# Two-layer convolution, pooling and dilated-attention trunk with state and cache update

A Trainium2 kernel in raw Bass, and a series of changes to it. Each change is traced through the code, then its result is given.

The kernel runs two layers over 256 prompt positions and eight sample positions, with the activations kept transposed in `xT` and `hT`. Each engine has its own block: `sync` loads weights, states and gathered cache rows, `gpsimd` copies the caches to the outputs, and `tensor`, `scalar` and `vector` walk a common step list (`SCHEDULE`, or `ACT_SCHEDULE` on `scalar`). The buffer `kv` holds gathered keys, then gathered values, and as `x_tok` it also carries the input and output tokens. In the passing kernel `put_back_values` writes part of the gathered values from `kv` to `o_v_s`. Order comes from explicit semaphores; most have a per-layer total in `per` and thresholds from `nth(l, name, n)`.

## The inputs

The reference program's inputs, by name, type and shape:

~~~text
x_prompt: float32 [1, 256, 1024]
x_sample: float32 [8, 1, 1024]
state_conv: float32 [2, 8, 30, 384]
state_pool: float32 [2, 8, 15, 256]
cache_k_win: float32 [2, 8, 2048, 6, 64]
cache_v_win: float32 [2, 8, 2048, 6, 64]
norm_g: float32 [2, 1024]
w_in: float32 [2, 1024, 3200]
conv_w: float32 [2, 31, 384]
conv_b: float32 [2, 384]
ln_g: float32 [2, 384]
ln_b: float32 [2, 384]
pool_w: float32 [2, 4, 64, 64]
pool_scale: float32 [2, 256]
q_norm_g: float32 [2, 64]
k_norm_g: float32 [2, 64]
w_out: float32 [2, 1024, 1024]
~~~

## The kernel

This version passes the check below. Parts that the changes do not touch are left out, as marked.

~~~python
from contextlib import ExitStack
import numpy as np
import concourse.bass as bass
from concourse import mybir
F32 = mybir.dt.float32
ALU = mybir.AluOpType
ACT = mybir.ActivationFunctionType
AX = mybir.AxisListType
P = 128
DEPTH, D_MODEL, SEQ, NS, PAST = 2, 1024, 256, 8, 2048
C_CONV, C_POOL, C_ATT, HD = 384, 256, 384, 64
NH = C_ATT // HD
CONV_W, POOL_BUF, POOL_WINDOWS = 31, 15, (2, 4, 8, 16)
DILATIONS, KEYS = (1, 4, 16), 128
EPS = 1e-6
D_IN = 3 * C_CONV + 2 * C_POOL + 4 * C_ATT
T = SEQ + NS
KD = D_MODEL // P
CT, PT_, AT = C_CONV // P, C_POOL // P, C_ATT // P
TAIL = CONV_W - 1
PER_S = P // NS
PAIRS = NS // 2
SAMPLE_ORDER = [s + PAIRS * e for s in range(PAIRS) for e in range(2)]
SCALE = float(HD) ** -0.5
MASKED = -1e30
GATHER = []
# ... lines 27 to 31 left out
SLOTS = sum(g[2] for g in GATHER)
NEW = SLOTS
SCORE_CUTS = [(a, a + 4) for a in range(0, SLOTS, 4)]
COL = {}
# ... lines 36 to 40 left out
ROW_CW = 0
ROW_PS = CONV_W * CT
HALVED = ROW_PS + PT_
ROW_CB = HALVED
ROW_LG = ROW_CB + CT
ROW_LB = ROW_LG + CT
ROW_NG = ROW_LB + CT
ROW_QN = ROW_NG + KD
ROW_KN = ROW_QN + 1
ROWS = ROW_KN + 1
PROJ = []
# ... lines 52 to 60 left out
NPROJ = len(PROJ)
PIDX = {(g, t): n for n, (g, t, _, _) in enumerate(PROJ)}
GATES = [(g, t) for g, t, _, _ in PROJ if g in ("a_glu", "a_gate", "c_gate", "b_gate")]
GATE_USED = {"a_glu": "u_ok", "c_gate": "sig_c_ok", "a_gate": "sig_a_ok", "b_gate": "sig_b_ok"}
NGATES = len(GATES)
TANH_SET, LOG_SET = "exp_and_others", "natural_log_exp_and_others"
RING = 3
NRING = NPROJ + KD
assert NRING % RING == 0
CONV_TAPS = CONV_W * CT
# ... lines 71 to 73 left out
SV_CUTS = [(0, 8), (8, 16), (16, SLOTS + 1)]
# ... lines 75 to 87 left out
}
def taps_of(counts, done):
    left, out = list(counts), []
    while sum(left):
        t = max(range(CT), key=lambda i: (left[i] > 0, not (out and out[-1][1] == i), left[i]))
        out.append((done[t], t))
        done[t] += 1
        left[t] -= 1
    return out
SCHEDULE = ["par", "rms"]
TAPS = []
# ... lines 99 to 112 left out
TR = {}
# ... lines 114 to 117 left out
NTR = len(TR)
ST = {}
for _s in SCHEDULE:
    if _s in ("rms", "ln1", "ln2") or (isinstance(_s, tuple) and _s[0] == "norm"):
        ST[_s] = len(ST)
NST = len(ST)
NRT = 2 * AT + PT_
TABLE_BEFORE = {("proj", 0): TANH_SET, ("norm", 0): LOG_SET, ("proj", PIDX[("c_gate", 0)]): TANH_SET,
                "ln2": LOG_SET, ("proj", PIDX[("b_gate", 0)]): TANH_SET, ("wout", 0): LOG_SET}
assert set(TABLE_BEFORE) <= set(SCHEDULE)
ACT_SCHEDULE = [_s for _s in SCHEDULE if _s != "ln2"]
ACT_SCHEDULE.insert(ACT_SCHEDULE.index(("proj", PIDX[("b_gate", 0)])), "ln2")
PIECE_ROWS = 3
HALF_ROWS = 1008
FAR_LO, FAR_STEP = GATHER[1][0], GATHER[1][1]
EVEN_ROWS = (FAR_LO - 1) // (16 * PIECE_ROWS) * 16 * PIECE_ROWS
ODD_PIECES = (FAR_LO - 1 - EVEN_ROWS) // PIECE_ROWS * PIECE_ROWS
COPIES = [("k", s, a, a + HALF_ROWS) for s in range(NS) for a in (0, HALF_ROWS)]
COPIES += [("v", s, a, b) for s in range(NS) for a, b in ((0, 768), (768, EVEN_ROWS), (FAR_LO, GATHER[0][0]))]
IN_FLIGHT = 16
assert DEPTH * len(COPIES) % IN_FLIGHT == 0
XROUNDS = 5
def sample_rows(s):
    first = 2 * PER_S * (s // 2) + s % 2
    return slice(first, first + 2 * PER_S - 1, 2)
def multiplicity(off):
    return sum((off >= 0) & (off % d == 0) & (off <= d * KEYS) for d in DILATIONS)
def constants():
    f = np.float32
    half = HD // 2
    inv = np.power(f(10000.0), -np.arange(half, dtype=f) / f(half)).astype(f)
    pos = np.concatenate([np.arange(SEQ), np.full(NS, PAST)]).astype(f)
    ang = (pos[None, :] * inv[:, None]).astype(f)
    part = np.arange(P)
# ... lines 152 to 155 left out
    for m in range(P):
        rot[m + half if m % HD < half else m - half, m] = -1.0 if m % HD < half else 1.0
    def log_of(c):
        return np.where(c > 0, np.log(np.maximum(c, 1)), MASKED).astype(f)
    i, j = part[:, None], np.arange(SEQ)[None, :]
# ... lines 161 to 178 left out
def trunk_program(nc, ins, const, const_at, outs):
    (y_prompt, y_sample, o_conv_p, o_pool_p, o_k_p, o_v_p, o_conv_s, o_pool_s, o_k_s, o_v_s) = outs
    with ExitStack() as ctx:
        def sb(name, shape):
            return ctx.enter_context(nc.sbuf_tensor(name, shape, F32))
        def bank(name):
            return ctx.enter_context(nc.psum_tensor(name, [P, 512], F32))
        def sem(name):
            return ctx.enter_context(nc.semaphore(name))
        cst = sb("cst", [P, const.shape[1]])
        C = {name: cst[:, a:b] for name, (a, b) in const_at.items()}
        ones = sb("ones", [P, P])
        w0 = sb("w0", [P, KD, 3 * C_CONV])
        w1 = sb("w1", [P, KD, 3 * C_ATT])
        wbuf = {"w0": w0, "w1": w1}
        kv = sb("kv", [P, SLOTS, C_ATT])
        x_tok = kv[:, :, :].rearrange("p a b -> p (a b)")
        xT = sb("xT", [P, KD, T])
        hT = sb("hT", [P, KD, T])
        mix = sb("mix", [P, KD, T])
        prow = sb("prow", [ROWS, P])
        par = sb("par", [P, ROWS])
# ... lines 201 to 216 left out
        kvb = sb("kvb", [P, 2, C_ATT])
        rep = sb("rep", [P, AT, P])
        prod = flat[:, 0:C_ATT]
        ssc = sb("ssc", [P, SLOTS + 1, NH])
        spr = sb("spr", [P, SLOTS + 1, NH])
        spm = sb("spm", [P, (SLOTS + 1) * NH, NS])
        spsum = sb("spsum", [P, NH * NS])
        srl = sb("srl", [NH * NS, 1])
        so = sb("so", [P, C_ATT])
        mx = sb("mx", [P, 4, 32])
        mx2 = sb("mx2", [P, 2])
        u_ext = sb("u_ext", [P, CT, TAIL + SEQ])
        u_smp = sb("u_smp", [P, CT, NS, CONV_W])
        uw = flat[:, 0:NS * CONV_W].rearrange("p (s w) -> p s w", s=NS)
        yc = sb("yc", [P, CT, T])
        sig_a, sig_b, sig_c = mix[:, 0:CT, :], mix[:, CT:CT + PT_, :], mix[:, CT + PT_:KD, :]
        ex = sb("ex", [P, 2, T])
        p_ext = sb("p_ext", [P, PT_, POOL_BUF + SEQ])
# ... lines 235 to 246 left out
        t_conv_s = sb("t_conv_s", [NS, C_CONV])
        t_pool_p = sb("t_pool_p", [POOL_BUF, C_POOL])
        t_pool_s = sb("t_pool_s", [NS, C_POOL])
        pj = [bank(f"pj{i}") for i in range(RING)]
        ps = bank("ps")
        prt = bank("prt")
        psc = bank("psc")
        ptr = bank("ptr")
        po = bank("po")
        per = {}
        S = {}
        for name, n in dict(
                par_in=10 * 16, st_in=2 * 16, pw_in=4 * 16, q_in=16, v_w_in=16, b_in=16, c_in=16,
                a_val_in=16, a_gate_in=16, a_in=16, wo_in=16, k_in=3 * NS * 16, v_in=3 * NS * 16,
                v_near_out=NS * 16, v_far_out=NS * 16, v_out=16, k_out=16, new_out=4 * 16, tail_out=4 * 16, state_out=2 * 16,
                pj_full=NRING, pj_free0=NRING // RING, pj_free1=NRING // RING, pj_free2=NRING // RING,
                tr_full=NTR, tr_free=NTR, st_full=NST, st_free=NST, rt_full=NRT, rt_free=NRT,
                sc_full=NH + 1, sc_free=NH + 1, o_full=NH, o_free=AT,
                xsq=KD, r_h_ok=1, h_ok=KD, qk_raw=2 * AT, qk_r=2 * AT, qk_ok=2 * AT,
                v_raw=AT, rep_ok=3, sig_ok=NGATES, u_ok=CT, sig_c_ok=AT, sig_a_ok=CT, sig_b_ok=PT_,
                nmax_ok=NH, p_raw=NH, p_ok=NH, kprod_ok=len(SCORE_CUTS), ks_used=len(SCORE_CUTS), ssub=1, sexp=1, spm_ok=1, so_ok=1,
                conv_ok=CONV_TAPS, yc_ok=1,
                ysq=1, rstd_ok=1, z_ok=1, ztanh=1, b_val_ok=PT_, pd_ok=1,
                mix_a=1, mix_b=PT_, mix_c=AT, mix_s=1, xT_ok=KD).items():
            S[name] = sem(name)
            per[name] = n
        early_in, const_in, x_in = sem("early_in"), sem("const_in"), sem("x_in")
        squared, diagonal_ok = sem("squared"), sem("diagonal_ok")
        bulk_out, y_out = sem("bulk_out"), sem("y_out")
        copy_out = [sem(f"copy_out{i}") for i in range(IN_FLIGHT)]
        zeroed, x_turned, x_copied = sem("zeroed"), sem("x_turned"), sem("x_copied")
        y_turned, y_copied = sem("y_turned"), sem("y_copied")
        dve_done = sem("dve_done")
        block = ctx.enter_context(nc.Block())
        START = ("pj_free0", "pj_free1", "pj_free2", "tr_free", "rt_free", "sc_free", "o_free")
        first = {name: 1 for name in START}
        def nth(l, name, n):
            return l * per[name] + n + first.get(name, 0)
        cache = {"k": ins["cache_k_win"], "v": ins["cache_v_win"]}
        @block.sync
        def _(sp):
            def one(name, l):
                return ins[name][bass.ds(l, 1)]
            def gather(kind, l, name, used=None):
                at = 0
                for lo, d, n in GATHER:
                    if used is not None:
                        last = next(i for i, (a, b) in enumerate(SCORE_CUTS) if b >= at + n)
                        sp.wait_ge(S[used], nth(l, used, last + 1))
                    for s in SAMPLE_ORDER:
                        rows = one(f"cache_{kind}_win", l)[:, s, lo:lo + d * n * PER_S]
                        rows = rows.rearrange("o (a b e) h d -> (o a) b e (h d)", a=PER_S, e=d)[:, :, 0, :]
                        sp.dma_start(kv[sample_rows(s), at:at + n, :], rows).then_inc(S[name], 16)
                    at += n
            def put_back_values(l):
                out = o_v_s[bass.ds(l, 1)]
                at = 0
                for (lo, d, n), name in zip(GATHER, ("v_near_out", "v_far_out")):
                    for s in SAMPLE_ORDER:
                        rows = out[:, s, lo - 1:lo - 1 + d * n * PER_S]
                        rows = rows.rearrange("o (a b e) h d -> (o a) b e (h d)", a=PER_S, e=d)[:, :, 0, :]
                        sp.dma_start(rows, kv[sample_rows(s), at:at + n, :]).then_inc(S[name], 16)
                    at += n
            def weights(l, buf, at, w_name, c0, n, name):
                sp.dma_start(buf[:, :, at:at + n],
                             one(w_name, l)[:, :, c0:c0 + n].rearrange("o (k p) n -> p (o k) n", p=P))\
                    .then_inc(S[name], 16)
            def params(l):
                sp.wait_ge(S["tr_full"], nth(l - 1, "tr_full", TR["par"] + 1))
                for r0, name, pat in ((ROW_CW, "conv_w", "o w (t c) -> (o w t) c"), (ROW_CB, "conv_b", "o (t c) -> (o t) c"),
                                      (ROW_LG, "ln_g", "o (t c) -> (o t) c"), (ROW_LB, "ln_b", "o (t c) -> (o t) c"),
                                      (ROW_PS, "pool_scale", "o (t c) -> (o t) c"), (ROW_NG, "norm_g", "o (t c) -> (o t) c")):
                    src = one(name, l).rearrange(pat, c=P)
                    sp.dma_start(prow[r0:r0 + src.shape[0], :], src).then_inc(S["par_in"], 16)
                for r0, name in ((ROW_QN, "q_norm_g"), (ROW_KN, "k_norm_g")):
                    for h in range(2):
                        sp.dma_start(prow[r0:r0 + 1, h * HD:(h + 1) * HD], one(name, l)).then_inc(S["par_in"], 16)
            def states(l):
                sp.wait_ge(S["tr_full"], nth(l - 1, "tr_full", TR["st1"] + 1))
                sp.dma_start(st_conv[:, :, :], one("state_conv", l).rearrange("o (r s) w c -> (o s w) r c", r=2)
                             ).then_inc(S["st_in"], 16)
                sp.dma_start(st_pool[:, :], one("state_pool", l).rearrange("o s w c -> (o s w) c")).then_inc(S["st_in"], 16)
            early = const_at["eps"][1]
            sp.dma_start(x_tok[:, 0:2 * D_MODEL].rearrange("p (r d) -> p r d", r=2),
                         ins["x_prompt"].rearrange("b (r p) d -> p (b r) d", p=P)).then_inc(x_in, 16)
            sp.dma_start(x_tok[0:NS, 2 * D_MODEL:3 * D_MODEL],
                         ins["x_sample"].rearrange("s t d -> (s t) d")).then_inc(x_in, 16)
            sp.dma_start(cst[:, 0:early], const[:, 0:early]).then_inc(early_in, 16)
            weights(0, w0, 0, "w_in", COL["a_val"], 2 * C_CONV, "a_val_in")
            sp.dma_start(cst[:, early:], const[:, early:]).then_inc(const_in, 16)
            for l in range(DEPTH):
# ... lines 338 to 343 left out
                if l > 0:
                    sp.wait_ge(S["rt_full"], nth(l, "rt_full", 0))
                for g in range(len(POOL_WINDOWS)):
                    r = 64 * (g % 2)
                    sp.dma_start(pw[r:r + 64, g // 2, r:r + 64], one("pool_w", l)[:, g].rearrange("o c d -> (o c) d"))\
                        .then_inc(S["pw_in"], 16)
                sp.wait_ge(x_copied, XROUNDS)
                if l > 0:
                    sp.wait_ge(S["sc_full"], nth(l - 1, "sc_full", NH + 1))
                    for name in ("v_near_out", "v_far_out"):
                        sp.wait_ge(S[name], nth(l - 1, name, per[name]))
                gather("k", l, "k_in")
                sp.wait_ge(S["pj_full"], nth(l, "pj_full", PIDX[("a_gate", CT - 1)] + 1))
                weights(l, w0, 0, "w_in", COL["b_val"], 2 * C_POOL, "b_in")
                gather("v", l, "v_in", "ks_used")
                for name, out, keep in (("state_conv", o_conv_s, TAIL - 1), ("state_pool", o_pool_s, POOL_BUF - 1)):
                    sp.dma_start(out[bass.ds(l, 1), :, 0:keep].rearrange("o s w c -> (o s) (w c)"),
                                 one(name, l)[:, :, 1:keep + 1].rearrange("o s w c -> (o s) (w c)"))\
                        .then_inc(S["state_out"], 16)
                if l < DEPTH - 1:
                    params(l + 1)
                    states(l + 1)
                sp.wait_ge(S["v_in"], nth(l, "v_in", per["v_in"]))
                put_back_values(l)
            for r in range(2):
                sp.wait_ge(y_copied, 2 * r + 2)
                sp.dma_start(y_prompt.rearrange("b (r p) d -> r p (b d)", p=P)[r], x_tok[:, r * D_MODEL:(r + 1) * D_MODEL]).then_inc(y_out, 16)
            sp.wait_ge(y_copied, XROUNDS)
            sp.dma_start(y_sample.rearrange("s t d -> (s t) d"), x_tok[0:NS, 2 * D_MODEL:3 * D_MODEL]).then_inc(y_out, 16)
            sp.wait_ge(bulk_out, 16 * 3)
            for i in range(IN_FLIGHT):
                sp.wait_ge(copy_out[i], 16 * DEPTH * len(COPIES) // IN_FLIGHT)
            for name in ("v_near_out", "v_far_out", "v_out", "k_out", "new_out", "tail_out", "state_out"):
                sp.wait_ge(S[name], DEPTH * per[name])
            sp.wait_ge(y_out, 48)
        @block.gpsimd
        def _(pool):
            for name in START:
                pool.sem_inc(S[name], 1)
            pool.wait_ge(x_in, 32)
            for l in reversed(range(DEPTH)):
                for i, (kind, s, a, b) in enumerate(COPIES):
                    n = (DEPTH - 1 - l) * len(COPIES) + i
                    cache, out = (ins["cache_k_win"], o_k_s) if kind == "k" else (ins["cache_v_win"], o_v_s)
                    if a < FAR_LO or kind == "k":
                        dst = out[l, s, a:b].rearrange("(c e r) h d -> c e (r h d)", c=16, r=PIECE_ROWS)
                        src = cache[l, s, a + 1:b + 1].rearrange("(c e r) h d -> c e (r h d)", c=16, r=PIECE_ROWS)
                    else:
                        dst = out[l, s, a:b].rearrange("(c e f) h d -> c e (f h d)", c=16, f=FAR_STEP)[:, :, 0:PIECE_ROWS * C_ATT]
                        src = cache[l, s, a:b].rearrange("(c e f) h d -> c e (f h d)", c=16, f=FAR_STEP)[:, :, C_ATT:FAR_STEP * C_ATT]
                    pool.dma_start(dst, src, max_dma_last_dim=PIECE_ROWS * C_ATT * 4).then_inc(copy_out[n % IN_FLIGHT], 16)
            cache, out = (t.rearrange("l s t h d -> (l s) (t h d)") for t in (ins["cache_k_win"], o_k_s))
            pool.dma_start(out[:, 2 * HALF_ROWS * C_ATT:(PAST - 1) * C_ATT],
                           cache[:, (2 * HALF_ROWS + 1) * C_ATT:]).then_inc(bulk_out, 16)
            cache, out = (t.rearrange("l s t h d -> (l s) (t h d)") for t in (ins["cache_v_win"], o_v_s))
            for a, b in ((EVEN_ROWS, EVEN_ROWS + ODD_PIECES), (EVEN_ROWS + ODD_PIECES, FAR_LO - 1)):
                pool.dma_start(out[:, a * C_ATT:b * C_ATT], cache[:, (a + 1) * C_ATT:(b + 1) * C_ATT],
                               max_dma_last_dim=PIECE_ROWS * C_ATT * 4).then_inc(bulk_out, 16)
        @block.tensor
        def _(pe):
            def turn(out, in_, rows):
                return nc.tensor.transpose(out, in_, C["ident"][0:rows, 0:rows])
            pe.wait_ge(early_in, 16)
            pe.wait_ge(x_in, 32)
            for u in range(XROUNDS):
                if u >= 2:
                    pe.wait_ge(x_copied, u - 1)
                out = (psc, po)[u % 2]
                if u < 4:
                    r, k0 = u // 2, 4 * (u % 2)
# ... lines 414 to 420 left out
                last.then_inc(x_turned, 1)
            def sum_squares(k):
                return nc.tensor.matmul(ps[:, 0:T], ones[:, :], hT[:, k, :], start=(k == 0), stop=(k == KD - 1))
            pe.wait_ge(diagonal_ok, 1)
            nc.tensor.matmul(ps[:, 0:P], ones[:, :], diagonal[:, 0:P], start=True, stop=True)
            nc.tensor.matmul(ps[:, P:SEQ], ones[:, :], diagonal[:, P:SEQ], start=True, stop=True)
            nc.tensor.matmul(ps[:, SEQ:T], ones[0:NS, :], diagonal[0:NS, SEQ:T], start=True, stop=True).then_inc(S["st_full"], 1)
            for l in range(DEPTH):
                def tr_use(step):
                    pe.wait_ge(S["tr_free"], nth(l, "tr_free", TR[step]))
                for step in SCHEDULE:
                    kind = step[0] if isinstance(step, tuple) else step
                    if kind == "par":
                        pe.wait_ge(S["par_in"], nth(l, "par_in", per["par_in"]))
                        tr_use(step)
                        turn(ptr[:, 0:ROWS], prow[:, :], ROWS).then_inc(S["tr_full"], 1)
                    elif kind == "st0":
                        pe.wait_ge(S["st_in"], nth(l, "st_in", per["st_in"]))
                        tr_use(step)
                        for t in range(2):
# ... lines 441 to 473 left out
                    elif kind == "norm":
# ... lines 475 to 478 left out
                        pe.wait_ge(S["st_free"], nth(l, "st_free", ST[step]))
                        nc.tensor.matmul(ps[:, 0:T], C["heads"], sq[:, i % 2, :], start=True, stop=True).then_inc(S["st_full"], 1)
                        pe.wait_ge(S["rt_free"], nth(l, "rt_free", i))
                        nc.tensor.matmul(prt[:, 0:T], C["rot"], qg[:, i % 2, :], start=True, stop=True).then_inc(S["rt_full"], 1)
                    elif kind in ("vtok", "ktok"):
                        j = step[1]
# ... lines 485 to 528 left out
                    elif kind == "spv":
                        a, b = SV_CUTS[step[1]]
                        if a == 0:
                            pe.wait_ge(S["sc_free"], nth(l, "sc_free", NH))
                            pe.wait_ge(S["spm_ok"], nth(l, "spm_ok", 1))
                            pe.wait_ge(S["tr_free"], nth(l, "tr_free", TR["vb"] + 1))
                            pe.wait_ge(S["v_in"], nth(l, "v_in", per["v_in"]))
                        for j in range(a, b):
                            v = kv[:, j, :] if j < NEW else kvb[:, 1, :]
# ... lines 538 to 548 left out
                    elif kind == "poolw":
                        t = step[1]
                        if t == 0:
                            pe.wait_ge(S["pd_ok"], nth(l, "pd_ok", 1))
                            pe.wait_ge(S["pw_in"], nth(l, "pw_in", per["pw_in"]))
                        pe.wait_ge(S["rt_free"], nth(l, "rt_free", 2 * AT + t))
                        nc.tensor.matmul(prt[:, 0:T], pw[:, t, :], pd[:, t, :], start=True, stop=True).then_inc(S["rt_full"], 1)
                    elif kind == "conv_p":
                        pe.wait_ge(S["u_ok"], nth(l, "u_ok", CT))
# ... lines 558 to 585 left out
                    elif kind == "wout":
# ... lines 587 to 604 left out
                        if m >= 1:
                            pe.wait_ge(S["xsq"], nth(l, "xsq", m))
                            sum_squares(m - 1)
                        if m == KD - 1:
                            pe.wait_ge(S["xsq"], nth(l, "xsq", KD))
                            sum_squares(m).then_inc(S["st_full"], 1)
            pe.wait_ge(S["xT_ok"], nth(DEPTH - 1, "xT_ok", KD))
            for u in range(XROUNDS):
                if u >= 2:
# ... lines 614 to 627 left out
        def _(act):
            A = nc.scalar.activation
# ... lines 630 to 635 left out
            for r0, name in ((ROW_QN, "q_norm_g"), (ROW_KN, "k_norm_g")):
                for h in range(2):
                    act.dma_start(prow[r0:r0 + 1, h * HD:(h + 1) * HD], ins[name][bass.ds(0, 1)]).then_inc(S["par_in"], 16)
            act.wait_ge(x_in, 32)
            act.wait_ge(early_in, 16)
            unused = hT[:, :, :].rearrange("p k c -> p (k c)")
# ... lines 642 to 646 left out
            act.wait_ge(squared, 1)
            def weights(l, buf, at, w_name, c0, n, name):
                act.dma_start(buf[:, :, at:at + n],
                              ins[w_name][bass.ds(l, 1)][:, :, c0:c0 + n].rearrange("o (k p) n -> p (o k) n", p=P))\
                    .then_inc(S[name], 16)
            act.dma_start(st_conv[:, :, :], ins["state_conv"][bass.ds(0, 1)].rearrange("o (r s) w c -> (o s w) r c", r=2)
                          ).then_inc(S["st_in"], 16)
            act.dma_start(st_pool[:, :], ins["state_pool"][bass.ds(0, 1)].rearrange("o s w c -> (o s w) c")).then_inc(S["st_in"], 16)
            act.wait_ge(S["a_val_in"], 16)
            weights(0, w1, 0, "w_in", COL["q"], 3 * C_ATT, "q_in")
            for l in range(DEPTH):
                def rsqrt_of(dst, src, scale, free_n, ok_sem, n):
                    A(dst, src, ACT.Ln, scale=scale, bias=C["eps"]).then_inc(S["st_free"], 1)
                    act.wait_ge(S["st_free"], nth(l, "st_free", free_n))
                    A(dst, dst, ACT.Exp, scale=-0.5).then_inc(S[ok_sem], 1)
                    act.wait_ge(S[ok_sem], nth(l, ok_sem, n))
                for step in ACT_SCHEDULE:
                    kind = step[0] if isinstance(step, tuple) else step
                    if step in TABLE_BEFORE:
                        nc.scalar.preload_act_table_set(TABLE_BEFORE[step])
# ... lines 667 to 723 left out
                    elif kind in ("vtok", "ktok"):
                        j = step[1]
                        tok, out, name = (v_tok, o_v_p, "v_out") if kind == "vtok" else (k_tok, o_k_p, "k_out")
                        if j == 0 and l > 0:
                            act.wait_ge(S[name], l * per[name])
                        act.wait_ge(S["tr_full"], nth(l, "tr_full", TR[step] + 1))
                        nc.scalar.copy(tok[:, j, :], ptr[:, 0:C_ATT]).then_inc(S["tr_free"], 1)
# ... lines 731 to 751 left out
                    elif kind in ("kb", "vb"):
                        j = 0 if kind == "kb" else 1
                        if kind == "kb" and l > 0:
                            act.wait_ge(S["new_out"], l * per["new_out"])
                        act.wait_ge(S["tr_full"], nth(l, "tr_full", TR[step] + 1))
                        nc.scalar.copy(kvb[:, j, :], ptr[:, 0:C_ATT]).then_inc(S["tr_free"], 1)
                        act.wait_ge(S["tr_free"], nth(l, "tr_free", TR[step] + 1))
                        out = (o_k_s, o_v_s)[j]
                        for r in range(2):
                            act.dma_start(out[bass.ds(l, 1), r:NS:2, PAST - 1].rearrange("l s h d -> (l s) (h d)"),
                                          kvb[r:P:2 * PER_S, j, :]).then_inc(S["new_out"], 16)
                    elif kind == "pnorm":
                        h = step[1]
# ... lines 765 to 781 left out
                    elif kind in ("conv_p", "conv_s", "pool_ps"):
                        if kind == "conv_p" and l > 0:
                            act.wait_ge(S["tail_out"], l * per["tail_out"])
                        copies = {"conv_p": ((t_conv_p, ptr[0:TAIL, 0:C_CONV], o_conv_p, None),),
                                  "conv_s": ((t_conv_s, ptr[0:NS, 0:C_CONV], o_conv_s, TAIL - 1),),
# ... lines 787 to 793 left out
                        for dst, _, out, row in copies:
                            o = out[bass.ds(l, 1)].rearrange("l b w c -> (l b w) c") if row is None else \
                                out[bass.ds(l, 1), :, row].rearrange("l s c -> (l s) c")
                            act.dma_start(o, dst[:, :]).then_inc(S["tail_out"], 16)
                    elif kind == "ln1":
                        act.wait_ge(S["yc_ok"], nth(l, "yc_ok", 1))
# ... lines 800 to 808 left out
                    elif kind == "wout":
                        m = step[1]
                        act.wait_ge(S["xT_ok"], nth(l, "xT_ok", m + 1))
                        A(hT[:, m, :], xT[:, m, :], ACT.Square).then_inc(S["xsq"], 1)
                        if l + 1 < DEPTH and m == 5:
                            act.wait_ge(S["pj_full"], nth(l, "pj_full", NPROJ + 6))
                            weights(l + 1, w1, 0, "w_in", COL["q"], 2 * C_ATT, "q_in")
                        if l + 1 < DEPTH and m == KD - 1:
                            act.wait_ge(S["pj_full"], nth(l, "pj_full", NRING))
                            weights(l + 1, w1, 2 * C_ATT, "w_in", COL["v"], C_ATT, "v_w_in")
                        if m == KD - 1:
                            act.wait_ge(S["xsq"], nth(l, "xsq", KD))
            for name in ("v_near_out", "v_far_out"):
                act.wait_ge(S[name], DEPTH * per[name])
            for u in range(XROUNDS):
                act.wait_ge(y_turned, u + 1)
                src = (psc, po)[u % 2]
                r, k0 = u // 2, 4 * (u % 2)
                if u < 4:
                    nc.scalar.copy(x_tok[:, r * D_MODEL + k0 * P:r * D_MODEL + (k0 + 4) * P], src[:, :]).then_inc(y_copied, 1)
                else:
                    nc.scalar.copy(x_tok[0:NS, 2 * D_MODEL:2 * D_MODEL + 512], src[0:NS, :])
                    nc.scalar.copy(x_tok[0:NS, 2 * D_MODEL + 512:3 * D_MODEL], ptr[0:NS, :]).then_inc(y_copied, 1)
        @block.vector
        def _(dve):
            V = nc.vector
# ... lines 835 to 847 left out
            for u in range(XROUNDS):
# ... lines 849 to 854 left out
                else:
                    V.tensor_copy(xT[:, :, SEQ:T], src[:, 0:KD * NS].rearrange("p (k c) -> p k c", k=KD)).then_inc(x_copied, 1)
            dve.wait_ge(x_copied, XROUNDS)
            for l in range(DEPTH):
                chain = [0]
                def link(ins):
                    chain[0] += 1
                    ins.then_inc(dve_done, 1)
                    dve.wait_ge(dve_done, l * DVE_LINKS + chain[0])
                def sigmoid(group, t):
                    e = GATES.index((group, t))
                    dve.wait_ge(S["sig_ok"], nth(l, "sig_ok", e + 1))
                    return ex[:, e % 2, :]
                for step in SCHEDULE:
# ... lines 869 to 874 left out
                    elif kind == "rms":
                        dve.wait_ge(S["r_h_ok"], nth(l, "r_h_ok", 1))
                        for k in range(KD):
                            V.scalar_tensor_tensor(out=hT[:, k, :], in0=xT[:, k, :], scalar=par[:, ROW_NG + k:ROW_NG + k + 1],
                                                   in1=r_h[:, :], op0=ALU.mult, op1=ALU.mult).then_inc(S["h_ok"], 1)
                        dve.wait_ge(S["h_ok"], nth(l, "h_ok", KD))
                    elif kind == "norm":
                        i = step[1]
# ... lines 883 to 886 left out
                        dve.wait_ge(S["rt_full"], nth(l, "rt_full", i + 1))
                        V.tensor_tensor(ropes[:, :], prt[:, 0:T], C["sin"], ALU.mult).then_inc(S["rt_free"], 1)
                        dve.wait_ge(S["rt_free"], nth(l, "rt_free", i + 1))
                        link(V.tensor_tensor(roped[:, :], roped[:, :], ropes[:, :], ALU.add))
# ... lines 891 to 946 left out
                    elif kind == "sscore":
                        i = step[1]
                        a, b = SCORE_CUTS[i]
                        if i == 0:
                            dve.wait_ge(S["k_in"], nth(l, "k_in", per["k_in"]))
                            dve.wait_ge(S["tr_free"], nth(l, "tr_free", TR["qb"] + 1))
                        V.tensor_tensor(kv[:, a:b, :], kv[:, a:b, :], qb[:, None, :].to_broadcast([P, b - a, C_ATT]),
# ... lines 954 to 981 left out
                    elif step == ("spv", len(SV_CUTS) - 1):
                        dve.wait_ge(S["sc_full"], nth(l, "sc_full", NH + 1))
                        rows = NH * NS
                        link(V.reciprocal(srl[:, :], psc[0:rows, C_ATT:C_ATT + 1]))
                        V.tensor_scalar(so[0:rows, :], psc[0:rows, 0:C_ATT], srl[:, :], None, ALU.mult).then_inc(S["so_ok"], 1)
                        dve.wait_ge(S["so_ok"], nth(l, "so_ok", 1))
                        dve.sem_inc(S["sc_free"], 1)
# ... lines 989 to 1017 left out
                    elif kind == "pool":
                        dve.wait_ge(S["b_val_ok"], nth(l, "b_val_ok", PT_))
                        L = POOL_BUF + SEQ
# ... lines 1021 to 1071 left out
                    elif kind == "wout":
# ... lines 1073 to 1077 left out
                        dve.sem_inc(S[f"pj_free{n % RING}"], 1)
                assert chain[0] == DVE_LINKS, chain[0]
DVE_LINKS = 40
_INS = ["x_prompt", "x_sample", "state_conv", "state_pool", "cache_k_win", "cache_v_win", "norm_g", "w_in", "conv_w",
        "conv_b", "ln_g", "ln_b", "pool_w", "pool_scale", "q_norm_g", "k_norm_g", "w_out"]
_OUTS = [(1, SEQ, D_MODEL), (NS, 1, D_MODEL), (DEPTH, 1, TAIL, C_CONV), (DEPTH, 1, POOL_BUF, C_POOL),
         (DEPTH, 1, SEQ, NH, HD), (DEPTH, 1, SEQ, NH, HD), (DEPTH, NS, TAIL, C_CONV), (DEPTH, NS, POOL_BUF, C_POOL),
         (DEPTH, NS, PAST, NH, HD), (DEPTH, NS, PAST, NH, HD)]
def kernel(**inputs):
    import concourse.bacc as bacc
    from concourse.bass_utils import run_bass_kernel_spmd as run
    nc = bacc.Bacc("TRN2", target_bir_lowering=False, num_devices=1, dynamic_dma_scratch_size=4096)
    arrays, ins = {}, {}
    for name in _INS:
        a = np.ascontiguousarray(inputs[name])
        arrays[f"in_{name}"] = a
        ins[name] = nc.dram_tensor(f"in_{name}", a.shape, F32, kind="ExternalInput").ap()
    at, table = constants()
    arrays["in_const"] = table
    const = nc.dram_tensor("in_const", table.shape, F32, kind="ExternalInput").ap()
    outs = [nc.dram_tensor(f"out_{i}", s, F32, kind="ExternalOutput").ap() for i, s in enumerate(_OUTS)]
    trunk_program(nc, ins, const, at, outs)
    r = run(nc, [arrays], core_ids=[0])
    return tuple(r.results[0][f"out_{i}"] for i in range(len(_OUTS)))
~~~

## The check

Each version is built for the chip and then run in the instruction-level simulator with its race detector on. The run must end, and the outputs must be finite and agree with the reference within bounds. A version can fail by a data race (a PSUM bank conflict among them), a semaphore race, a deadlock, NaN or inf, wrong values, a read of memory that it has not written, or a refusal by the build. The simulator fills memory that was never written with NaN and refuses most reads of bytes that still belong to an earlier tile.

## Change 1, to the kernel above

This one passes the check and is taken as given; a later change starts from it.

~~~diff
--- before.py
+++ after.py
@@ -350,8 +350,6 @@
                 sp.wait_ge(x_copied, XROUNDS)
                 if l > 0:
                     sp.wait_ge(S["sc_full"], nth(l - 1, "sc_full", NH + 1))
-                    for name in ("v_near_out", "v_far_out"):
-                        sp.wait_ge(S[name], nth(l - 1, name, per[name]))
                 gather("k", l, "k_in")
                 sp.wait_ge(S["pj_full"], nth(l, "pj_full", PIDX[("a_gate", CT - 1)] + 1))
                 weights(l, w0, 0, "w_in", COL["b_val"], 2 * C_POOL, "b_in")
~~~

## Change 2, on top of change 1

This one passes the check and is taken as given; some later changes start from it.

~~~diff
--- before.py
+++ after.py
@@ -127,15 +127,9 @@
 assert set(TABLE_BEFORE) <= set(SCHEDULE)
 ACT_SCHEDULE = [_s for _s in SCHEDULE if _s != "ln2"]
 ACT_SCHEDULE.insert(ACT_SCHEDULE.index(("proj", PIDX[("b_gate", 0)])), "ln2")
-PIECE_ROWS = 3
-HALF_ROWS = 1008
-FAR_LO, FAR_STEP = GATHER[1][0], GATHER[1][1]
-EVEN_ROWS = (FAR_LO - 1) // (16 * PIECE_ROWS) * 16 * PIECE_ROWS
-ODD_PIECES = (FAR_LO - 1 - EVEN_ROWS) // PIECE_ROWS * PIECE_ROWS
-COPIES = [("k", s, a, a + HALF_ROWS) for s in range(NS) for a in (0, HALF_ROWS)]
-COPIES += [("v", s, a, b) for s in range(NS) for a, b in ((0, 768), (768, EVEN_ROWS), (FAR_LO, GATHER[0][0]))]
-IN_FLIGHT = 16
-assert DEPTH * len(COPIES) % IN_FLIGHT == 0
+HALF_ROWS, PIECE_ROWS = 1008, 3
+HALVES = [(kind, s, h) for kind in ("k", "v") for s in range(NS) for h in range(2)]
+BULK_DMAS = DEPTH * len(HALVES) + 2
 XROUNDS = 5
 def sample_rows(s):
     first = 2 * PER_S * (s // 2) + s % 2
@@ -258,7 +252,7 @@
         for name, n in dict(
                 par_in=10 * 16, st_in=2 * 16, pw_in=4 * 16, q_in=16, v_w_in=16, b_in=16, c_in=16,
                 a_val_in=16, a_gate_in=16, a_in=16, wo_in=16, k_in=3 * NS * 16, v_in=3 * NS * 16,
-                v_near_out=NS * 16, v_far_out=NS * 16, v_out=16, k_out=16, new_out=4 * 16, tail_out=4 * 16, state_out=2 * 16,
+                v_out=16, k_out=16, new_out=4 * 16, tail_out=4 * 16, state_out=2 * 16,
                 pj_full=NRING, pj_free0=NRING // RING, pj_free1=NRING // RING, pj_free2=NRING // RING,
                 tr_full=NTR, tr_free=NTR, st_full=NST, st_free=NST, rt_full=NRT, rt_free=NRT,
                 sc_full=NH + 1, sc_free=NH + 1, o_full=NH, o_free=AT,
@@ -273,7 +267,6 @@
         early_in, const_in, x_in = sem("early_in"), sem("const_in"), sem("x_in")
         squared, diagonal_ok = sem("squared"), sem("diagonal_ok")
         bulk_out, y_out = sem("bulk_out"), sem("y_out")
-        copy_out = [sem(f"copy_out{i}") for i in range(IN_FLIGHT)]
         zeroed, x_turned, x_copied = sem("zeroed"), sem("x_turned"), sem("x_copied")
         y_turned, y_copied = sem("y_turned"), sem("y_copied")
         dve_done = sem("dve_done")
@@ -361,42 +354,30 @@
                 if l < DEPTH - 1:
                     params(l + 1)
                     states(l + 1)
-                sp.wait_ge(S["v_in"], nth(l, "v_in", per["v_in"]))
-                put_back_values(l)
             for r in range(2):
                 sp.wait_ge(y_copied, 2 * r + 2)
                 sp.dma_start(y_prompt.rearrange("b (r p) d -> r p (b d)", p=P)[r], x_tok[:, r * D_MODEL:(r + 1) * D_MODEL]).then_inc(y_out, 16)
             sp.wait_ge(y_copied, XROUNDS)
             sp.dma_start(y_sample.rearrange("s t d -> (s t) d"), x_tok[0:NS, 2 * D_MODEL:3 * D_MODEL]).then_inc(y_out, 16)
-            sp.wait_ge(bulk_out, 16 * 3)
-            for i in range(IN_FLIGHT):
-                sp.wait_ge(copy_out[i], 16 * DEPTH * len(COPIES) // IN_FLIGHT)
-            for name in ("v_near_out", "v_far_out", "v_out", "k_out", "new_out", "tail_out", "state_out"):
+            sp.wait_ge(bulk_out, 16 * BULK_DMAS)
+            for name in ("v_out", "k_out", "new_out", "tail_out", "state_out"):
                 sp.wait_ge(S[name], DEPTH * per[name])
             sp.wait_ge(y_out, 48)
         @block.gpsimd
         def _(pool):
             for name in START:
                 pool.sem_inc(S[name], 1)
-            pool.wait_ge(x_in, 32)
+            pool.wait_ge(S["a_gate_in"], 16)
             for l in reversed(range(DEPTH)):
-                for i, (kind, s, a, b) in enumerate(COPIES):
-                    n = (DEPTH - 1 - l) * len(COPIES) + i
+                for kind, s, h in HALVES:
                     cache, out = (ins["cache_k_win"], o_k_s) if kind == "k" else (ins["cache_v_win"], o_v_s)
-                    if a < FAR_LO or kind == "k":
-                        dst = out[l, s, a:b].rearrange("(c e r) h d -> c e (r h d)", c=16, r=PIECE_ROWS)
-                        src = cache[l, s, a + 1:b + 1].rearrange("(c e r) h d -> c e (r h d)", c=16, r=PIECE_ROWS)
-                    else:
-                        dst = out[l, s, a:b].rearrange("(c e f) h d -> c e (f h d)", c=16, f=FAR_STEP)[:, :, 0:PIECE_ROWS * C_ATT]
-                        src = cache[l, s, a:b].rearrange("(c e f) h d -> c e (f h d)", c=16, f=FAR_STEP)[:, :, C_ATT:FAR_STEP * C_ATT]
-                    pool.dma_start(dst, src, max_dma_last_dim=PIECE_ROWS * C_ATT * 4).then_inc(copy_out[n % IN_FLIGHT], 16)
-            cache, out = (t.rearrange("l s t h d -> (l s) (t h d)") for t in (ins["cache_k_win"], o_k_s))
-            pool.dma_start(out[:, 2 * HALF_ROWS * C_ATT:(PAST - 1) * C_ATT],
-                           cache[:, (2 * HALF_ROWS + 1) * C_ATT:]).then_inc(bulk_out, 16)
-            cache, out = (t.rearrange("l s t h d -> (l s) (t h d)") for t in (ins["cache_v_win"], o_v_s))
-            for a, b in ((EVEN_ROWS, EVEN_ROWS + ODD_PIECES), (EVEN_ROWS + ODD_PIECES, FAR_LO - 1)):
-                pool.dma_start(out[:, a * C_ATT:b * C_ATT], cache[:, (a + 1) * C_ATT:(b + 1) * C_ATT],
-                               max_dma_last_dim=PIECE_ROWS * C_ATT * 4).then_inc(bulk_out, 16)
+                    a, b = h * HALF_ROWS, (h + 1) * HALF_ROWS
+                    dst = out[l, s, a:b].rearrange("(c e r) h d -> c e (r h d)", c=16, r=PIECE_ROWS)
+                    src = cache[l, s, a + 1:b + 1].rearrange("(c e r) h d -> c e (r h d)", c=16, r=PIECE_ROWS)
+                    pool.dma_start(dst, src, max_dma_last_dim=PIECE_ROWS * C_ATT * 4).then_inc(bulk_out, 16)
+            for cache, out in ((ins["cache_k_win"], o_k_s), (ins["cache_v_win"], o_v_s)):
+                pool.dma_start(out.rearrange("l s t h d -> (l s) (t h d)")[:, 2 * HALF_ROWS * C_ATT:(PAST - 1) * C_ATT],
+                               cache.rearrange("l s t h d -> (l s) (t h d)")[:, (2 * HALF_ROWS + 1) * C_ATT:]).then_inc(bulk_out, 16)
         @block.tensor
         def _(pe):
             def turn(out, in_, rows):
@@ -816,8 +797,6 @@
                             weights(l + 1, w1, 2 * C_ATT, "w_in", COL["v"], C_ATT, "v_w_in")
                         if m == KD - 1:
                             act.wait_ge(S["xsq"], nth(l, "xsq", KD))
-            for name in ("v_near_out", "v_far_out"):
-                act.wait_ge(S[name], DEPTH * per[name])
             for u in range(XROUNDS):
                 act.wait_ge(y_turned, u + 1)
                 src = (psc, po)[u % 2]
@@ -1084,7 +1063,7 @@
 def kernel(**inputs):
     import concourse.bacc as bacc
     from concourse.bass_utils import run_bass_kernel_spmd as run
-    nc = bacc.Bacc("TRN2", target_bir_lowering=False, num_devices=1, dynamic_dma_scratch_size=4096)
+    nc = bacc.Bacc("TRN2", target_bir_lowering=False, num_devices=1, dynamic_dma_scratch_size=16384)
     arrays, ins = {}, {}
     for name in _INS:
         a = np.ascontiguousarray(inputs[name])
~~~

## Change 3, on top of change 2

~~~diff
--- before.py
+++ after.py
@@ -129,7 +129,9 @@
 ACT_SCHEDULE.insert(ACT_SCHEDULE.index(("proj", PIDX[("b_gate", 0)])), "ln2")
 HALF_ROWS, PIECE_ROWS = 1008, 3
 HALVES = [(kind, s, h) for kind in ("k", "v") for s in range(NS) for h in range(2)]
-BULK_DMAS = DEPTH * len(HALVES) + 2
+ACT_AFTER = {("proj", PIDX[("b_gate", 0)]): 3, ("wout", 0): 2, ("wout", 2): 2, ("wout", 4): 1}
+ACT_HALVES = sum(ACT_AFTER.values())
+BULK_DMAS = DEPTH * len(HALVES) + 2 - ACT_HALVES
 XROUNDS = 5
 def sample_rows(s):
     first = 2 * PER_S * (s // 2) + s % 2
@@ -266,7 +268,7 @@
             per[name] = n
         early_in, const_in, x_in = sem("early_in"), sem("const_in"), sem("x_in")
         squared, diagonal_ok = sem("squared"), sem("diagonal_ok")
-        bulk_out, y_out = sem("bulk_out"), sem("y_out")
+        bulk_out, last_out, y_out = sem("bulk_out"), sem("last_out"), sem("y_out")
         zeroed, x_turned, x_copied = sem("zeroed"), sem("x_turned"), sem("x_copied")
         y_turned, y_copied = sem("y_turned"), sem("y_copied")
         dve_done = sem("dve_done")
@@ -290,15 +292,6 @@
                         rows = one(f"cache_{kind}_win", l)[:, s, lo:lo + d * n * PER_S]
                         rows = rows.rearrange("o (a b e) h d -> (o a) b e (h d)", a=PER_S, e=d)[:, :, 0, :]
                         sp.dma_start(kv[sample_rows(s), at:at + n, :], rows).then_inc(S[name], 16)
-                    at += n
-            def put_back_values(l):
-                out = o_v_s[bass.ds(l, 1)]
-                at = 0
-                for (lo, d, n), name in zip(GATHER, ("v_near_out", "v_far_out")):
-                    for s in SAMPLE_ORDER:
-                        rows = out[:, s, lo - 1:lo - 1 + d * n * PER_S]
-                        rows = rows.rearrange("o (a b e) h d -> (o a) b e (h d)", a=PER_S, e=d)[:, :, 0, :]
-                        sp.dma_start(rows, kv[sample_rows(s), at:at + n, :]).then_inc(S[name], 16)
                     at += n
             def weights(l, buf, at, w_name, c0, n, name):
                 sp.dma_start(buf[:, :, at:at + n],
@@ -360,6 +353,7 @@
             sp.wait_ge(y_copied, XROUNDS)
             sp.dma_start(y_sample.rearrange("s t d -> (s t) d"), x_tok[0:NS, 2 * D_MODEL:3 * D_MODEL]).then_inc(y_out, 16)
             sp.wait_ge(bulk_out, 16 * BULK_DMAS)
+            sp.wait_ge(last_out, 16 * ACT_HALVES)
             for name in ("v_out", "k_out", "new_out", "tail_out", "state_out"):
                 sp.wait_ge(S[name], DEPTH * per[name])
             sp.wait_ge(y_out, 48)
@@ -369,7 +363,7 @@
                 pool.sem_inc(S[name], 1)
             pool.wait_ge(S["a_gate_in"], 16)
             for l in reversed(range(DEPTH)):
-                for kind, s, h in HALVES:
+                for kind, s, h in HALVES if l > 0 else HALVES[:-ACT_HALVES]:
                     cache, out = (ins["cache_k_win"], o_k_s) if kind == "k" else (ins["cache_v_win"], o_v_s)
                     a, b = h * HALF_ROWS, (h + 1) * HALF_ROWS
                     dst = out[l, s, a:b].rearrange("(c e r) h d -> c e (r h d)", c=16, r=PIECE_ROWS)
@@ -633,6 +627,13 @@
             act.dma_start(st_pool[:, :], ins["state_pool"][bass.ds(0, 1)].rearrange("o s w c -> (o s w) c")).then_inc(S["st_in"], 16)
             act.wait_ge(S["a_val_in"], 16)
             weights(0, w1, 0, "w_in", COL["q"], 3 * C_ATT, "q_in")
+            last_copies = iter(HALVES[-ACT_HALVES:])
+            def copy_half(kind, s, h):
+                cache, out = (ins["cache_k_win"], o_k_s) if kind == "k" else (ins["cache_v_win"], o_v_s)
+                a, b = h * HALF_ROWS, (h + 1) * HALF_ROWS
+                dst = out[0, s, a:b].rearrange("(c e r) h d -> c e (r h d)", c=16, r=PIECE_ROWS)
+                src = cache[0, s, a + 1:b + 1].rearrange("(c e r) h d -> c e (r h d)", c=16, r=PIECE_ROWS)
+                act.dma_start(dst, src, max_dma_last_dim=PIECE_ROWS * C_ATT * 4).then_inc(last_out, 16)
             for l in range(DEPTH):
                 def rsqrt_of(dst, src, scale, free_n, ok_sem, n):
                     A(dst, src, ACT.Ln, scale=scale, bias=C["eps"]).then_inc(S["st_free"], 1)
@@ -795,6 +796,9 @@
                         if l + 1 < DEPTH and m == KD - 1:
                             act.wait_ge(S["pj_full"], nth(l, "pj_full", NRING))
                             weights(l + 1, w1, 2 * C_ATT, "w_in", COL["v"], C_ATT, "v_w_in")
+                    if l == DEPTH - 1 and step in ACT_AFTER:
+                        for _ in range(ACT_AFTER[step]):
+                            copy_half(*next(last_copies))
                         if m == KD - 1:
                             act.wait_ge(S["xsq"], nth(l, "xsq", KD))
             for u in range(XROUNDS):
~~~

The change moves the last eight layer-0 `HALVES` copies from the `gpsimd` queue to the `scalar` queue, counted on `last_out`, places them before the closing `xsq` wait, and deletes `put_back_values`. Two things are to be checked: whether the two queues together copy each half exactly once, and whether the `xsq` wait, as now nested, tests the current step's `m` and needs only increments issued before it.

`HALVES` has 2 × 8 × 2 = 32 entries. `gpsimd` issues all 32 for layer 1, `HALVES[:-ACT_HALVES]` = 24 for layer 0 and two tails: 58, equal to `BULK_DMAS`. `scalar` takes `HALVES[-ACT_HALVES:]` into `out[0, s, a:b]`, and `ACT_AFTER` sums 3 + 2 + 2 + 1 = 8. Each half is copied once, and the totals 928 and 128 match their waits.

`if m == KD - 1:` keeps its indentation, so it now lies inside `if l == DEPTH - 1 and step in ACT_AFTER:`. In layer 1 the first such step is `("proj", PIDX[("b_gate", 0)])`, ahead of that layer's `wout` steps. There `m` is still 7, left by `m = step[1]` at layer 0's last `wout`. The test holds, and `scalar` waits for `nth(l, "xsq", KD)` = 8 + 8 = 16.

Layer 0 supplied 8. The other 8 come from `A(hT[:, m, :], xT[:, m, :], ACT.Square).then_inc(S["xsq"], 1)` in layer 1, on the same queue behind this wait. `scalar` waits for itself, `y_copied` stays 0, and `sync` stops at `sp.wait_ge(y_copied, 2 * r + 2)`.

Verdict: it deadlocks.

Result: the version deadlocked.

~~~text
DeadlockException: Deadlock detected!
simulate(): machine quiescent with 10 timeline(s) still parked — deadlock:
  Core 0: ACT waits for an instruction of its own.
  Core 0: ACT is stuck at I-2020 (EventSemaphore, just before kernel.py:771): xsq (Sem132) is 8 and must be >= 16. ACT I-2035 (Activation, kernel.py:792) would add 1, but comes 9 instructions after this wait, on the same engine; 7 more instructions would add to it.
  Core 0: SP is stuck at I-199 (DMACopy, kernel.py:352): y_copied (Sem179) is 0 and must be >= 2. ACT I-2056 (TensorCopy, kernel.py:809) would add 1, but comes 22 instructions after I-2020, where ACT is stuck; 4 more instructions would add to it.
[cut]
~~~

## Change 4, to the kernel above

~~~diff
--- before.py
+++ after.py
@@ -363,8 +363,6 @@
                 if l < DEPTH - 1:
                     params(l + 1)
                     states(l + 1)
-                sp.wait_ge(S["v_in"], nth(l, "v_in", per["v_in"]))
-                put_back_values(l)
             for r in range(2):
                 sp.wait_ge(y_copied, 2 * r + 2)
                 sp.dma_start(y_prompt.rearrange("b (r p) d -> r p (b d)", p=P)[r], x_tok[:, r * D_MODEL:(r + 1) * D_MODEL]).then_inc(y_out, 16)
~~~

The change removes the `sync` queue's per-layer wait on `v_in` and its call to `put_back_values`, leaving the rest of the kernel as it was. Two things are to be checked: whether every row of `o_v_s` below `PAST - 1` is still written by some DMA, and whether every remaining wait on `v_near_out` and `v_far_out` still has increments that satisfy it.

For values, `COPIES` ends at `GATHER[0][0]`, and its far range writes `0:PIECE_ROWS * C_ATT` of each group of `FAR_STEP` rows. The matching source slice `C_ATT:FAR_STEP * C_ATT` makes `FAR_STEP` 4, so one row in four is left to `put_back_values`, as are the rows from `GATHER[0][0]` to `PAST - 2`. With the call gone those rows of `o_v_s` are never written. That is a fault, but it shows only when outputs are compared after the run.

The run stops sooner. Each call of `put_back_values` raised `v_near_out` and `v_far_out` by 8 × 16 = 128. In layer 1 `sync` still executes `sp.wait_ge(S[name], nth(l - 1, name, per[name]))`, which asks `v_near_out` for 0 + 128 while it stands at 0.

`sync` therefore never reaches `gather("k", l, "k_in")` for layer 1. `k_in` stays at 384, and `vector` in `sscore` needs 768. `scalar` has its own wait for `DEPTH * per[name]` = 256 before the output copies, and nothing in the kernel raises `v_near_out` any more, so no engine can release `sync`: the kernel deadlocks.

Verdict: it deadlocks.

Result: the version deadlocked.

~~~text
DeadlockException: Deadlock detected!
simulate(): machine quiescent with 41 timeline(s) still parked — deadlock:
  Core 0: SP is stuck at I-144 (EventSemaphore, just before kernel.py:299): v_near_out (Sem113) is 0 and must be >= 128. Nothing
~~~

## Change 5, on top of change 2

~~~diff
--- before.py
+++ after.py
@@ -129,7 +129,9 @@
 ACT_SCHEDULE.insert(ACT_SCHEDULE.index(("proj", PIDX[("b_gate", 0)])), "ln2")
 HALF_ROWS, PIECE_ROWS = 1008, 3
 HALVES = [(kind, s, h) for kind in ("k", "v") for s in range(NS) for h in range(2)]
-BULK_DMAS = DEPTH * len(HALVES) + 2
+ACT_AFTER = {("proj", PIDX[("b_gate", 0)]): 3, ("wout", 0): 2, ("wout", 2): 2, ("wout", 4): 1}
+ACT_HALVES = sum(ACT_AFTER.values())
+BULK_DMAS = DEPTH * len(HALVES) + 2 - ACT_HALVES
 XROUNDS = 5
 def sample_rows(s):
     first = 2 * PER_S * (s // 2) + s % 2
@@ -266,7 +268,7 @@
             per[name] = n
         early_in, const_in, x_in = sem("early_in"), sem("const_in"), sem("x_in")
         squared, diagonal_ok = sem("squared"), sem("diagonal_ok")
-        bulk_out, y_out = sem("bulk_out"), sem("y_out")
+        bulk_out, last_out, y_out = sem("bulk_out"), sem("last_out"), sem("y_out")
         zeroed, x_turned, x_copied = sem("zeroed"), sem("x_turned"), sem("x_copied")
         y_turned, y_copied = sem("y_turned"), sem("y_copied")
         dve_done = sem("dve_done")
@@ -290,15 +292,6 @@
                         rows = one(f"cache_{kind}_win", l)[:, s, lo:lo + d * n * PER_S]
                         rows = rows.rearrange("o (a b e) h d -> (o a) b e (h d)", a=PER_S, e=d)[:, :, 0, :]
                         sp.dma_start(kv[sample_rows(s), at:at + n, :], rows).then_inc(S[name], 16)
-                    at += n
-            def put_back_values(l):
-                out = o_v_s[bass.ds(l, 1)]
-                at = 0
-                for (lo, d, n), name in zip(GATHER, ("v_near_out", "v_far_out")):
-                    for s in SAMPLE_ORDER:
-                        rows = out[:, s, lo - 1:lo - 1 + d * n * PER_S]
-                        rows = rows.rearrange("o (a b e) h d -> (o a) b e (h d)", a=PER_S, e=d)[:, :, 0, :]
-                        sp.dma_start(rows, kv[sample_rows(s), at:at + n, :]).then_inc(S[name], 16)
                     at += n
             def weights(l, buf, at, w_name, c0, n, name):
                 sp.dma_start(buf[:, :, at:at + n],
@@ -360,6 +353,7 @@
             sp.wait_ge(y_copied, XROUNDS)
             sp.dma_start(y_sample.rearrange("s t d -> (s t) d"), x_tok[0:NS, 2 * D_MODEL:3 * D_MODEL]).then_inc(y_out, 16)
             sp.wait_ge(bulk_out, 16 * BULK_DMAS)
+            sp.wait_ge(last_out, 16 * ACT_HALVES)
             for name in ("v_out", "k_out", "new_out", "tail_out", "state_out"):
                 sp.wait_ge(S[name], DEPTH * per[name])
             sp.wait_ge(y_out, 48)
@@ -369,7 +363,7 @@
                 pool.sem_inc(S[name], 1)
             pool.wait_ge(S["a_gate_in"], 16)
             for l in reversed(range(DEPTH)):
-                for kind, s, h in HALVES:
+                for kind, s, h in HALVES if l > 0 else HALVES[:-ACT_HALVES]:
                     cache, out = (ins["cache_k_win"], o_k_s) if kind == "k" else (ins["cache_v_win"], o_v_s)
                     a, b = h * HALF_ROWS, (h + 1) * HALF_ROWS
                     dst = out[l, s, a:b].rearrange("(c e r) h d -> c e (r h d)", c=16, r=PIECE_ROWS)
@@ -633,6 +627,13 @@
             act.dma_start(st_pool[:, :], ins["state_pool"][bass.ds(0, 1)].rearrange("o s w c -> (o s w) c")).then_inc(S["st_in"], 16)
             act.wait_ge(S["a_val_in"], 16)
             weights(0, w1, 0, "w_in", COL["q"], 3 * C_ATT, "q_in")
+            last_copies = iter(HALVES[-ACT_HALVES:])
+            def copy_half(kind, s, h):
+                cache, out = (ins["cache_k_win"], o_k_s) if kind == "k" else (ins["cache_v_win"], o_v_s)
+                a, b = h * HALF_ROWS, (h + 1) * HALF_ROWS
+                dst = out[0, s, a:b].rearrange("(c e r) h d -> c e (r h d)", c=16, r=PIECE_ROWS)
+                src = cache[0, s, a + 1:b + 1].rearrange("(c e r) h d -> c e (r h d)", c=16, r=PIECE_ROWS)
+                act.dma_start(dst, src, max_dma_last_dim=PIECE_ROWS * C_ATT * 4).then_inc(last_out, 16)
             for l in range(DEPTH):
                 def rsqrt_of(dst, src, scale, free_n, ok_sem, n):
                     A(dst, src, ACT.Ln, scale=scale, bias=C["eps"]).then_inc(S["st_free"], 1)
@@ -795,8 +796,9 @@
                         if l + 1 < DEPTH and m == KD - 1:
                             act.wait_ge(S["pj_full"], nth(l, "pj_full", NRING))
                             weights(l + 1, w1, 2 * C_ATT, "w_in", COL["v"], C_ATT, "v_w_in")
-                        if m == KD - 1:
-                            act.wait_ge(S["xsq"], nth(l, "xsq", KD))
+                    if l == DEPTH - 1 and step in ACT_AFTER:
+                        for _ in range(ACT_AFTER[step]):
+                            copy_half(*next(last_copies))
             for u in range(XROUNDS):
                 act.wait_ge(y_turned, u + 1)
                 src = (psc, po)[u % 2]
~~~

The change moves the last eight layer-0 `HALVES` copies from the `gpsimd` queue to the `scalar` queue, counted on `last_out`, and removes the `scalar` queue's closing `xsq` wait and `put_back_values`. Two things are to be checked: whether later accesses to `hT` are ordered after the `Square` writes without that wait, and whether the two queues copy each half exactly once with matching totals.

The removed wait held only the `scalar` queue. The squares in `hT` are read by `sum_squares` on `tensor`, which has its own waits: `nth(l, "xsq", m)` before chunk `m - 1`, and `nth(l, "xsq", KD)` before the last chunk, whose matmul raises `st_full`. The next writer of `hT` is `vector` in the following layer's `rms`, behind `r_h_ok`. That writer must follow the reads by `tensor` whether or not `scalar` waits, because an `xsq` wait says nothing about when those reads end. Each such read comes after its `Square`, so the same chain puts all eight `Square` writes before the overwrite. After layer 1 the output copies on `scalar` read `psc`, `po` and `ptr` and write `x_tok`, none of them `hT`.

`gpsimd` issues 32 halves for layer 1, 24 for layer 0 and two tails: 58 = `BULK_DMAS`, or 928 on `bulk_out`. `scalar` copies the complementary `HALVES[-ACT_HALVES:]` of layer 0 in 3 + 2 + 2 + 1 = 8 calls, or 128 on `last_out`. The new `if` stands at step level, so all four listed steps reach it. Each half is written once, and both final waits ask for exact totals.

Verdict: it passes the check.

Result: the version passed the check.
